# A change to a kernel

A Trainium2 kernel in Tile for eight cores. Each change is traced through the code before it is run; then its result is given, and at the end why.

## The inputs

From the reference program:

~~~python
D_MODEL = 1024
BATCH = 1
SEQ = 1024
DEPTH = 1
HEAD_DIM = 64
DIFF_HEADS = 4
DIFF_WIDTH = DIFF_HEADS * 2 * HEAD_DIM
NSA_HEADS = 8
NSA_KV_HEADS = 2
NSA_GROUP = NSA_HEADS // NSA_KV_HEADS
NSA_WIDTH = NSA_HEADS * HEAD_DIM
NSA_KV_WIDTH = NSA_KV_HEADS * HEAD_DIM
CMP_BLOCK = 32
CMP_STRIDE = 16
CMP_HIDDEN = 128
SEL_BLOCK = 64
SEL_TOPN = 16
WINDOW = 512
N_GATES = 3 * NSA_HEADS
Q_BLOCK = 128
SEL_Q_BLOCK = 32
MIX_WIDTH = DIFF_WIDTH + NSA_WIDTH
D_FF = -(-8 * D_MODEL // (3 * 256)) * 256
N_ALIBI = DIFF_HEADS + NSA_HEADS
LN_EPS = 1e-5
RMS_EPS = 1e-5
NEG_INF = -1e30
DEEPNORM_ALPHA = (2.0 * DEPTH) ** 0.25
DEEPNORM_BETA = (8.0 * DEPTH) ** -0.25
OFF_DQ = 0
OFF_DK = OFF_DQ + DIFF_WIDTH
OFF_DV = OFF_DK + DIFF_WIDTH
OFF_NQ = OFF_DV + DIFF_WIDTH
OFF_CK = OFF_NQ + NSA_WIDTH
OFF_CV = OFF_CK + NSA_KV_WIDTH
OFF_SK = OFF_CV + NSA_KV_WIDTH
OFF_SV = OFF_SK + NSA_KV_WIDTH
OFF_WK = OFF_SV + NSA_KV_WIDTH
OFF_WV = OFF_WK + NSA_KV_WIDTH
N_IN = OFF_G + N_GATES
~~~

## The kernel

This version passes the check below.

~~~python
import contextlib
import numpy as np
import ml_dtypes
import concourse.bass as bass
from concourse import mybir
from concourse.kernels.custom_comms.mesh import tile_mesh_alltoall_device
F32 = mybir.dt.float32
BF = mybir.dt.bfloat16
ACT = mybir.ActivationFunctionType
ALU = mybir.AluOpType
GROUPS = [list(range(8))]
ALPHA = 2.0 ** 0.25
NEG = float(np.float32(ml_dtypes.bfloat16(-1e30)))
DFF = 2816
OFF_DQ, OFF_DK, OFF_DV, OFF_NQ = 0, 512, 1024, 1536
OFF_CK, OFF_CV, OFF_SK, OFF_SV, OFF_WK, OFF_WV, OFF_G = 2048, 2176, 2304, 2432, 2560, 2688, 2816
def input_shard_spec():
    return {}
def _split3(a):
    a = a.astype(np.float64)
    out = []
    for _ in range(3):
        t = a.astype(ml_dtypes.bfloat16)
        out.append(t)
        a = a - t.astype(np.float64)
    return np.stack(out)
def _tables():
    slopes = (2.0 ** (-8.0 * (np.arange(12) + 1) / 12)).astype(np.float32).astype(np.float64)
    aux = np.ones((8, 2, 12, 1024), ml_dtypes.bfloat16)
    pos = np.arange(1024)
    for c in range(8):
        for k, sl in enumerate((slopes[c // 2], slopes[4 + c])):
            aux[c, k, 0:3] = _split3(-8 * sl * pos)
            aux[c, k, 9:12] = _split3(8 * sl * pos)
    n = np.arange(63)
    p, f = np.arange(128)[:, None], np.arange(128)[None, :]
    tri_a = np.where(f > p, NEG, 0.0)
    tri_c = np.where(f <= p, NEG, 0.0)
    eye = np.eye(128)
    cm = np.concatenate([eye, tri_a, tri_c], 1).astype(ml_dtypes.bfloat16)
    mc = np.where((16 * n + 31)[None, :] <= pos[:, None], 0.0, NEG)
    mc = mc.reshape(8, 128, 63).transpose(1, 0, 2).reshape(128, 504)
    ah = float(ml_dtypes.bfloat16(ALPHA))
    cm2 = np.concatenate([eye * ah, eye * (ALPHA - ah), mc], 1).astype(ml_dtypes.bfloat16)
    mcT = np.where((16 * n + 31)[:, None] <= pos[None, :], 0.0, -1e30).astype(ml_dtypes.bfloat16)
    return aux, cm, cm2, mcT
def kernel(tc, ins, outs):
    nc = tc.nc
    out = outs[0]
    PE, V, S, G, SP = nc.tensor, nc.vector, nc.scalar, nc.gpsimd, nc.sync
    aux_np, cm_np, cm2_np, mcT_np = _tables()
    aux_d = nc.inline_tensor(aux_np, name="tab_aux")
    cm_d = nc.inline_tensor(cm_np, name="tab_cm")
    cm2_d = nc.inline_tensor(cm2_np, name="tab_cm2")
    mcT_d = nc.inline_tensor(mcT_np, name="tab_mct")
    x, w_in = ins["x"], ins["w_in"]
    pid = nc.sync.partition_id()
    pid_v = nc.vector.partition_id()
    with contextlib.ExitStack() as es:
        cst = es.enter_context(tc.sbuf_pool(name="cst", bufs=1))
        p1s = contextlib.ExitStack()
        wk = p1s.enter_context(tc.sbuf_pool(name="a1", bufs=1))
        ps = es.enter_context(tc.psum_pool(name="ps", bufs=1))
        def big():
            return ps.tile([128, 1024], F32, name="big", tag="big", bufs=3)
        def sm(shape, dt=F32):
            return ps.tile(shape, dt, name="sm", tag="sm", bufs=2)
        chunks = [(c, min(512, DFF - c)) for c in range(0, DFF, 512)]
        wgu = [cst.tile([128, 2, 8, 512], BF, name="wgu%d" % i, tag="wgu%d" % i) for i in range(4)]
        w_o = cst.tile([128, 8, 1024], BF, name="w_o")
        cm = cst.tile([128, 384], BF, name="cm")
        ident, triA, triC = [cm[:, 128 * k:128 * k + 128] for k in range(3)]
        cm2 = cst.tile([128, 760], BF, name="cm2")
        alh, all_ = cm2[:, 0:128], cm2[:, 128:256]
        mc = cm2[:, 256:760].rearrange("p (i n) -> p i n", n=63)
        xo = cst.tile([128, 1024], BF, name="xo")
        subg = cst.tile([128, 1], BF, name="subg")
        lnc = cst.tile([128, 2, 8], BF, name="lnc")
        lam = cst.tile([128, 4], F32, name="lam")
        subgf = cst.tile([128, 1], F32, name="subgf")
        lncf = cst.tile([128, 2, 8], F32, name="lncf")
        mhalf = cst.tile([128, 8], F32, name="mhalf")
        snd_d = cst.tile([128, 8, 128], BF, name="snd_d")
        rcv_d = cst.tile([128, 8, 128], BF, name="rcv_d")
        snd_n = cst.tile([128, 8, 64], BF, name="snd_n")
        rcv_n = cst.tile([128, 8, 64], BF, name="rcv_n")
        xT = wk.tile([128, 8, 1024], BF, name="xT")
        wA = wk.tile([128, 8, 128], BF, name="wA")
        wB = wk.tile([128, 8, 128], BF, name="wB")
        wV = wk.tile([128, 8, 164], BF, name="wV")
        xs = [wk.tile([128, 4608], BF, name="x_sb", tag="PT", bufs=2)[:, 0:4096].rearrange("p (b d) -> p b d", b=4) for _ in range(2)]
        ksnd = wk.tile([64, 1024], BF, name="ksnd")
        vsnd = wk.tile([128, 8, 32], BF, name="vsnd")
        kall = wk.tile([64, 8, 1024], BF, name="kall")
        vall = wk.tile([128, 8, 8, 32], BF, name="vall")
        qD, kD = [wk.tile([128, 1024], BF, name=n) for n in ("qD", "kD")]
        dvx = wk.tile([128, 8, 129], BF, name="dvx")
        w1 = wk.tile([128, 2, 16, 128], BF, name="w1")
        w2 = wk.tile([128, 128], BF, name="w2")
        pe = wk.tile([32, 128], BF, name="pe")
        lqs = wk.tile([128, 4, 64], BF, name="lqs")
        ck2 = wk.tile([128, 2, 1024], BF, name="ck2")
        mcT = wk.tile([63, 1024], BF, name="mcT")
        qC, qN, kS, kW = [wk.tile([128, 1024], BF, name=n) for n in ("qC", "qN", "kS", "kW")]
        svx = wk.tile([128, 8, 65], BF, name="svx")
        wvx = wk.tile([128, 8, 65], BF, name="wvx")
        gt = wk.tile([128, 8, 3], F32, name="gt")
        xr = x[0, :, :].rearrange("(b p) d -> p b d", p=128)
        def ldx(b):
            SP.dma_start(out=xs[b // 4][:, b % 4:b % 4 + 2, :], in_=xr[:, b:b + 2, :])
        def ldw(dst, off, n):
            SP.dma_start(out=dst, in_=w_in[0, :, bass.ds(off, n)].rearrange("(k p) c -> p k c", p=128))
        grp, r, hd = pid // 4, pid % 4, pid // 2
        SP.dma_start(out=cm[:], in_=cm_d[:, :])
        ldx(0)
        ldx(2)
        ldw(wA[:, :, 0:64], pid * 64 + OFF_DQ, 64)
        ldw(wA[:, :, 64:128], pid * 64 + OFF_DK, 64)
        ldx(4)
        ldx(6)
        ldw(wB[:, :, 0:64], pid * 64 + OFF_NQ, 64)
        ldw(wB[:, :, 64:128], grp * 64 + r * 128 + (r // 3) * 128 + OFF_CK, 64)
        for t in (qD, kD, qN, kS, kW):
            V.memset(t[64:128, :], 0.0)
        for t, q0 in ((kD, 64), (kS, 64), (kW, 96)):
            G.memset(t[q0:q0 + 1, :], 1.0)
        G.memset(mhalf[:], -0.5)
        epsc = cst.tile([128, 1], F32, name="epsc")
        G.memset(epsc[:], 1e-5)
        G.memset(dvx[:, :, 128:129], 1.0)
        G.memset(svx[:, :, 64:65], 1.0)
        G.memset(wvx[:, :, 64:65], 1.0)
        for t, k, q in ((qD, 0, 0), (kD, 0, 6), (qN, 1, 0), (kS, 1, 6), (kW, 1, 6)):
            SP.dma_start(out=t[65:71, :], in_=aux_d[bass.ds(pid, 1), k, q:q + 6, :].rearrange("a r c -> (a r) c"))
        ldw(wV[:, :, 0:128], hd * 128 + OFF_DV, 128)
        ldw(wV[:, :, 128:160], grp * 64 + (r % 2) * 32 + (r // 2) * 256 + OFF_SV, 32)
        ldw(wV[:, :, 160:163], pid * 3 + OFF_G, 3)
        def ldcmp(k, nm):
            SP.dma_start(out=w2[:, 64 * k:64 * k + 64], in_=ins["cmp_w2_" + nm][0, :, :])
            SP.dma_start(out=pe[16 * k:16 * k + 16, :], in_=ins["cmp_pe_" + nm][0, :, :].rearrange("(c a) d -> c (a d)", a=2))
        ldcmp(0, "k")
        ldcmp(1, "v")
        SP.dma_start(out=w1[:, 0, :, :], in_=ins["cmp_w1_k"][0, :, :].rearrange("(c p) h -> p c h", p=128))
        SP.dma_start(out=cm2[:], in_=cm2_d[:, :])
        SP.dma_start(out=mcT[:], in_=mcT_d[:, :])
        SP.dma_start(out=xo[:], in_=x[0, bass.ds(pid * 128, 128), :])
        for k, nm in enumerate(("diff_lq1", "diff_lk1", "diff_lq2", "diff_lk2")):
            SP.dma_start(out=lqs[:, k, :], in_=ins[nm][0:1, :].to_broadcast([128, 64]))
        SP.dma_start(out=lnc[:, 0, :], in_=ins["ln1_g"][0, :].rearrange("(k p) -> p k", p=128))
        SP.dma_start(out=lnc[:, 1, :], in_=ins["ln1_b"][0, :].rearrange("(k p) -> p k", p=128))
        SP.dma_start(out=subg[:], in_=ins["diff_subln_g"][0, :].rearrange("(p a) -> p a", a=1))
        wor = ins["w_out"][0, :, :].rearrange("(k p) c -> p k c", p=128)
        wr = [ins[nm][0, :, :].rearrange("(k p) c -> p k c", p=128) for nm in ("w_gate", "w_up")]
        def gu(ci):
            c, n = chunks[ci]
            return [(wgu[ci][:, a, k:k + 4, 0:n], wr[a][:, k:k + 4, c:c + n]) for k in (0, 4) for a in range(2)]
        def first(ap):
            return ap[0:1, 0, 0:1]
        pieces = [(w1[:, 1, :, :], ins["cmp_w1_v"][0, :, :].rearrange("(c p) h -> p c h", p=128))]
        pieces += [(w_o[:, k:k + 2, :], wor[:, k:k + 2, :]) for k in range(0, 8, 2)]
        for ci in range(4):
            pieces += gu(ci)
        def feed(m):
            dst, src = pieces.pop(0)
            V.tensor_copy(first(dst), m[0:1, :])
            SP.dma_start(out=dst, in_=src)
        def xpose(b0):
            pt = big()[:].bitcast(BF).rearrange("p (b k t) -> p b k t", b=2, k=8)
            for b in (b0, b0 + 1):
                for k in range(8):
                    PE.transpose(pt[:, b - b0, k, :], xs[b // 4][:, b % 4, k * 128:(k + 1) * 128], ident)
                if b in (1, 3, 6):
                    S.copy(xT[:, :, b * 128:(b + 1) * 128], pt[:, b - b0, :, :])
                else:
                    V.tensor_copy(xT[:, :, b * 128:(b + 1) * 128], pt[:, b - b0, :, :])
        def projT(w, h, dsts):
            pt = big()
            for k in range(8):
                PE.matmul(pt[:, 0:512], lhsT=w[:, k, :], rhs=xT[:, k, h * 512:(h + 1) * 512], start=(k == 0), stop=(k == 7))
            for lo, dst, eng in dsts:
                o, i = dst[0:64, h * 512:(h + 1) * 512], pt[lo:lo + 64, 0:512]
                if eng == "v":
                    V.tensor_copy(o, i)
                else:
                    S.copy(o, i)
        def projV(b0, b1):
            pt = sm([128, 3, 163])
            for b in range(b0, b1):
                for k in range(8):
                    PE.matmul(pt[:, b - b0, :], lhsT=xT[:, k, b * 128:(b + 1) * 128], rhs=wV[:, k, 0:163], start=(k == 0), stop=(k == 7))
            m = b1 - b0
            V.tensor_copy(vsnd[:, b0:b1, :], pt[:, 0:m, 128:160])
            V.tensor_copy(dvx[:, b0:b1, 0:128], pt[:, 0:m, 0:128])
            S.activation(gt[:, b0:b1, :], pt[:, 0:m, 160:163], ACT.Exp, scale=-1.0)
        class Task:
            def __init__(s, qT, kT, mrow, i, win, PT, mcol):
                s.__dict__.update(locals())
                s.lo = max(0, i - 4) if win else 0
                s.n = (i - s.lo + 1) * 128
                s.far = win and i >= 4
            def p1(s):
                i, n = s.i, s.n
                q = s.qT[:, i * 128:(i + 1) * 128]
                sp = big()
                d = n - 128
                cuts = sorted({0, d, n} | ({128} if s.far else set()) | {c for c in range(0, n, 512)})
                for c, e in zip(cuts, cuts[1:]):
                    msk = triA if c == d else (triC if s.far and c == 0 else None)
                    PE.matmul(sp[:, c:e], lhsT=q, rhs=s.kT[:, s.lo * 128 + c:s.lo * 128 + e], start=True, stop=msk is None)
                    if msk is not None:
                        PE.matmul(sp[:, c:e], lhsT=ident, rhs=msk, start=False, stop=True)
                V.tensor_reduce(out=s.mcol, in_=sp[:, 0:n], axis=mybir.AxisListType.X, op=ALU.max, negate=True)
            def pm(s):
                mp = sm([128, 128])
                a, i = s.mrow, s.i
                PE.matmul(mp[a:a + 1, :], lhsT=s.mcol, rhs=ident, start=True, stop=True)
                S.copy(s.qT[a:a + 1, i * 128:(i + 1) * 128], mp[a:a + 1, :])
            def p2(s):
                i, n = s.i, s.n
                q = s.qT[:, i * 128:(i + 1) * 128]
                sp = big()
                for j in range(s.lo, i + 1):
                    o = sp[:, (j - s.lo) * 128:(j - s.lo + 1) * 128]
                    msk = triA if j == i else (triC if s.far and j == s.lo else None)
                    PE.matmul(o, lhsT=s.kT[:, j * 128:(j + 1) * 128], rhs=q, start=True, stop=msk is None)
                    if msk is not None:
                        PE.matmul(o, lhsT=msk, rhs=ident, start=False, stop=True)
                if s.PT is None:
                    s.PT = wk.tile([128, 1024], BF, name="pt", tag="pt", bufs=4)
                S.activation(s.PT[:, 0:n], sp[:, 0:n], ACT.Exp, scale=0.125)
            def pv(s, o, vx, dv):
                for j in range(s.lo, s.i + 1):
                    a = (j - s.lo) * 128
                    PE.matmul(o, lhsT=s.PT[:, a:a + 128], rhs=vx[:, j, 0:dv + 1], start=(j == s.lo), stop=(j == s.i))
        for b in (0, 2):
            xpose(b)
        projT(wA, 0, [(0, qD, "v"), (64, kD, "s")])
        for b in (4, 6):
            xpose(b)
        projT(wA, 1, [(0, qD, "v"), (64, kD, "s")])
        PTD = wk.tile([128, 4608], BF, name="PTD", tag="PT", bufs=2)
        mall = wk.tile([128, 3, 8], BF, name="mall")
        D, off = [], 0
        for i in range(8):
            D.append(Task(qD, kD, 64, i, False, PTD[:, off:off + (i + 1) * 128], mall[:, 0, i:i + 1]))
            off += (i + 1) * 128
        L = [Task(qN, kS, 64, i, False, None, mall[:, 1, i:i + 1]) for i in range(8)]
        W = [Task(qN, kW, 96, i, True, None, mall[:, 2, i:i + 1]) for i in range(8)]
        projT(wB, 0, [(64, ksnd, "v"), (0, qN, "s")])
        projT(wB, 1, [(64, ksnd, "v"), (0, qN, "s")])
        D[0].p1()
        D[1].p1()
        D[0].pm()
        D[1].pm()
        D[2].p1()
        projV(0, 3)
        D[0].p2()
        D[3].p1()
        D[2].pm()
        projV(3, 6)
        D[1].p2()
        D[3].pm()
        feed(D[3].mcol)
        D[4].p1()
        projV(6, 8)
        D[2].p2()
        with tc.collective(replica_groups=GROUPS, shared_outs=[kall[:], vall[:]], sems=2) as cc:
            i1 = cc.remote_dma_broadcast_einops(kall[:], ksnd[:], remote_sem=cc.sems[0], repeat="R p f -> S p R f")
            i2 = cc.remote_dma_broadcast_einops(vall[:].rearrange("p r b c -> p r (b c)"), vsnd[:].rearrange("p b c -> p (b c)"), remote_sem=cc.sems[1], repeat="R p f -> S p R f")
            cc.wait_inc(cc.sems[0], i1, acquire=[kall[:]])
            cc.wait_inc(cc.sems[1], i2, acquire=[vall[:]])
        G.tensor_copy(qC[0:64, :], qN[0:64, :])
        V.tensor_scalar(gt[:], gt[:], 1.0, None, op0=ALU.add)
        V.reciprocal(gt[:], gt[:])
        D[5].p1()
        for k in (4, 5, 6, 7):
            D[k].pm()
            D[k - 1].p2()
            if k + 2 < 8:
                D[k + 2].p1()
            if k >= 5:
                feed(D[k].mcol)
        gv = (pid_v // 4) * 4
        def share(dst, k, cut=0):
            V.tensor_copy(dst, kall[:, bass.ds(gv + k, 1), cut:1024].rearrange("p a t -> p (a t)"))
        share(kS[0:64, :], 2)
        share(kW[0:64, :], 3)
        for k in range(2):
            share(ck2[0:64, k, :], k)
            share(ck2[64:128, k, 0:1023], k, 1)
        rl = wk.tile([128, 8, 4], F32, name="rl")
        acc = wk.tile([128, 8, 64], F32, name="acc")
        def pvD(i):
            o = sm([128, 129])
            D[i].pv(o[:], dvx, 128)
            rr = rl[:, i, 0:1]
            V.reciprocal(rr, o[:, 128:129])
            V.tensor_scalar(snd_d[:, i, :], o[:, 0:128], rr, None, op0=ALU.mult)
        def pvN(i):
            o = sm([128, 2, 65])
            L[i].pv(o[:, 0, :], svx, 64)
            W[i].pv(o[:, 1, :], wvx, 64)
            rr = rl[:, i, 1:3]
            V.reciprocal(rr, o[:, :, 64])
            V.tensor_tensor(out=rr, in0=rr, in1=gt[:, i, 1:3], op=ALU.mult)
            V.scalar_tensor_tensor(out=acc[:, i, :], in0=o[:, 0, 0:64], scalar=rr[:, 0:1], in1=acc[:, i, :], op0=ALU.mult, op1=ALU.add)
            V.scalar_tensor_tensor(out=snd_n[:, i, :], in0=o[:, 1, 0:64], scalar=rr[:, 1:2], in1=acc[:, i, :], op0=ALU.mult, op1=ALU.add)
        st = {}
        def cmp_a():
            peT = wk.tile([128, 32], BF, name="peT")
            ptp = sm([128, 32], BF)
            PE.transpose(ptp[:], pe[:], ident[0:32, 0:32])
            V.tensor_copy(peT[:], ptp[:])
            hp = sm([128, 2, 64])
            for kv in range(2):
                cview = ck2[:, kv, :].rearrange("p (n l) -> p l n", l=16)
                for c in range(16):
                    l = 2 * c
                    PE.matmul(hp[:, kv, 0:63], lhsT=w1[:, kv, c, :], rhs=cview[:, l % 16, l // 16:l // 16 + 63], start=(c == 0), stop=(c == 15))
                for c in range(16):
                    PE.matmul(hp[:, kv, 63:64], lhsT=w1[:, kv, c, :], rhs=peT[:, 16 * kv + c:16 * kv + c + 1], start=(c == 0), stop=(c == 15))
            hs = wk.tile([128, 2, 64], F32, name="hs")
            V.tensor_copy(hs[:], hp[:])
            hx = wk.tile([128, 2, 63], F32, name="hx")
            V.tensor_tensor(out=hx[:], in0=hs[:, :, 0:63], in1=hs[:, :, 63:64].to_broadcast([128, 2, 63]), op=ALU.add)
            h2 = wk.tile([128, 2, 63], F32, name="h2")
            V.tensor_tensor(out=h2[:], in0=hx[:], in1=hx[:], op=ALU.mult)
            V.tensor_scalar(h2[:], h2[:], 0.044715, 1.0, op0=ALU.mult, op1=ALU.add)
            V.tensor_tensor(out=h2[:], in0=h2[:], in1=hx[:], op=ALU.mult)
            S.activation(h2[:], h2[:], ACT.Tanh, scale=float(np.sqrt(2.0 / np.pi)))
            V.tensor_scalar(h2[:], h2[:], 1.0, 0.5, op0=ALU.add, op1=ALU.mult)
            hh = wk.tile([128, 2, 63], BF, name="hh")
            V.tensor_tensor(out=hh[:], in0=h2[:], in1=hx[:], op=ALU.mult)
            st["hh"] = hh
        def cmp_b():
            hh = st["hh"]
            kcT = wk.tile([65, 63], BF, name="kcT")
            G.memset(kcT[64:65, :], 1.0)
            vc = wk.tile([63, 65], BF, name="vc")
            G.memset(vc[:, 64:65], 1.0)
            kp = sm([64, 2, 64])
            PE.matmul(kp[:, 0, 0:63], lhsT=w2[:, 0:64], rhs=hh[:, 0, :], start=True, stop=True)
            PE.matmul(kp[0:63, 1, :], lhsT=hh[:, 1, :], rhs=w2[:, 64:128], start=True, stop=True)
            V.tensor_copy(kcT[0:64, :], kp[:, 0, 0:63])
            V.tensor_copy(vc[:, 0:64], kp[0:63, 1, :])
            st["kcT"], st["vc"] = kcT, vc
            mC = wk.tile([128, 8], BF, name="mC")
            sp = sm([128, 8, 64])
            for i in range(8):
                PE.matmul(sp[:, i, 0:63], lhsT=ident, rhs=mc[:, i, :], start=True, stop=False)
                PE.matmul(sp[:, i, 0:63], lhsT=qC[0:64, i * 128:(i + 1) * 128], rhs=kcT[0:64, :], start=False, stop=True)
            V.tensor_reduce(out=mC[:], in_=sp[:, :, 0:63], axis=mybir.AxisListType.X, op=ALU.max, negate=True)
            st["mC"] = mC
        def cmp_c():
            mC, kcT, vc = st["mC"], st["kcT"], st["vc"]
            mp = big()
            for i in range(8):
                PE.matmul(mp[64:65, i * 128:(i + 1) * 128], lhsT=mC[:, i:i + 1], rhs=ident, start=True, stop=True)
            S.copy(qC[64:65, :], mp[64:65, :])
            PTc = wk.tile([63, 1024], BF, name="PTc")
            sp = big()
            for c in (0, 512):
                PE.matmul(sp[0:63, c:c + 512], lhsT=ident[0:63, 0:63], rhs=mcT[:, c:c + 512], start=True, stop=False)
                PE.matmul(sp[0:63, c:c + 512], lhsT=kcT[:], rhs=qC[0:65, c:c + 512], start=False, stop=True)
            S.activation(PTc[:], sp[0:63, :], ACT.Exp, scale=0.125)
            G.memset(PTc[:, 0:31], 0.0)
            st["PTc"] = PTc
        def cmp_d(i0):
            PTc, vc = st["PTc"], st["vc"]
            o = sm([128, 4, 65])
            for a in range(4):
                PE.matmul(o[:, a, :], lhsT=PTc[:, (i0 + a) * 128:(i0 + a + 1) * 128], rhs=vc[:], start=True, stop=True)
            rr = rl[:, i0:i0 + 4, 3:4]
            V.tensor_scalar(rr, o[:, :, 64:65], 1e-30, None, op0=ALU.max)
            V.reciprocal(rr, rr)
            V.tensor_tensor(out=rr, in0=rr, in1=gt[:, i0:i0 + 4, 0:1], op=ALU.mult)
            V.tensor_tensor(out=acc[:, i0:i0 + 4, :], in0=o[:, :, 0:64], in1=rr.to_broadcast([128, 4, 64]), op=ALU.mult)
        oT = cst.tile([128, 8, 128], BF, name="oT")
        def rms():
            lscr = wk.tile([128, 64], F32, name="lscr")
            for k in range(2):
                V.scalar_tensor_tensor(out=lscr[:], in0=lqs[:, 2 * k, :], scalar=1.0, in1=lqs[:, 2 * k + 1, :], op0=ALU.mult, op1=ALU.mult, accum_out=lam[:, k:k + 1])
            S.activation(lam[:, 0:2], lam[:, 0:2], ACT.Exp)
            V.tensor_tensor(out=lam[:, 2:3], in0=lam[:, 1:2], in1=lam[:, 0:1], op=ALU.subtract)
            V.tensor_scalar(lam[:, 3:4], lam[:, 2:3], -0.2, None, op0=ALU.add)
            V.tensor_scalar(subgf[:], subg[:], 0.8, None, op0=ALU.mult)
            V.tensor_copy(lncf[:], lnc[:])
            od = wk.tile([128, 4, 128], F32, name="od")
            rd = rcv_d[:].rearrange("p (h c) e -> p h c e", c=2)
            V.scalar_tensor_tensor(out=od[:], in0=rd[:, :, 1, :], scalar=lam[:, 3:4], in1=rd[:, :, 0, :], op0=ALU.mult, op1=ALU.add)
            ss = wk.tile([128, 4], F32, name="ss")
            sq = wk.tile([128, 128], F32, name="sq")
            for h in range(4):
                V.scalar_tensor_tensor(out=sq[:], in0=od[:, h, :], scalar=1.0, in1=od[:, h, :], op0=ALU.mult, op1=ALU.mult, accum_out=ss[:, h:h + 1])
            V.tensor_scalar(ss[:], ss[:], 1.0 / 128, 1e-5, op0=ALU.mult, op1=ALU.add)
            G.tensor_tensor(out=ss[:], in0=ss[:], in1=mhalf[:, 0:4], op=ALU.pow)
            odn = wk.tile([128, 4, 128], BF, name="odn")
            for h in range(4):
                V.tensor_scalar(odn[:, h, :], od[:, h, :], ss[:, h:h + 1], None, op0=ALU.mult)
            tp = sm([128, 4, 128], BF)
            for h in range(4):
                PE.transpose(tp[:, h, :], odn[:, h, :], ident)
            V.tensor_scalar(oT[:, 0:4, :], tp[:], subgf[:], None, op0=ALU.mult)
        seq = []
        for i in range(7, -1, -1):
            seq += [W[i], L[i]]
        for s in range(20):
            if s < 16:
                seq[s].p1()
            if s == 0:
                D[7].p2()
            if s < 8:
                pvD(s)
            if s == 7:
                tile_mesh_alltoall_device(tc, rcv_d[:], snd_d[:], replica_groups=GROUPS)
            if 1 <= s < 17:
                seq[s - 1].pm()
                if s <= 13:
                    feed(seq[s - 1].mcol)
            if s == 2:
                cmp_a()
            if s == 2:
                for dst, k in ((svx, 0), (wvx, 2)):
                    V.tensor_copy(dst[:, :, 0:64].rearrange("p b (a c) -> p b a c", a=2), vall[:, bass.ds(gv + k, 2), :, :].rearrange("p a b c -> p b a c"))
            if s == 3:
                cmp_b()
            if s == 4:
                cmp_c()
            if s == 5:
                cmp_d(0)
                cmp_d(4)
            if s == 14:
                rms()
            if 2 <= s < 18:
                seq[s - 2].p2()
            if s >= 5 and s % 2 == 1 and s - 5 < 16:
                pvN(7 - (s - 5) // 2)
        mix = big()
        for h in range(2):
            sl = slice(h * 512, (h + 1) * 512)
            PE.matmul(mix[:, sl], lhsT=alh, rhs=xo[:, sl], start=True, stop=False)
            PE.matmul(mix[:, sl], lhsT=all_, rhs=xo[:, sl], start=False, stop=False)
            for k in range(4):
                PE.matmul(mix[:, sl], lhsT=oT[:, k, :], rhs=w_o[:, k, sl], start=False, stop=False)
        tile_mesh_alltoall_device(tc, rcv_n[:], snd_n[:], replica_groups=GROUPS)
        dsq = cst.tile([128, 2], F32, name="dsq")
        S.activation(dsq[:, 0:1], mhalf[:, 0:1], ACT.Sqrt, scale=-1.0)
        for dst, src in pieces:
            G.tensor_copy(first(dst), snd_n[0:1, 0, 0:1])
            SP.dma_start(out=dst, in_=src)
        p1s.close()
        wk = es.enter_context(tc.sbuf_pool(name="a2", bufs=1, reuse_waits="tile"))
        wgu += [wk.tile([128, 2, 8, n], BF, name="wgu%d" % ci) for ci, n in ((4, 512), (5, 256))]
        w_d = [wk.tile([128, 4, 1024], BF, name="w_d%d" % i) for i in range(6)]
        lnr = wk.tile([128, 4, 1024], BF, name="lnr")
        for dst, src in gu(4):
            SP.dma_start(out=dst, in_=src)
        for k, nm in enumerate(("ln1_g", "ln1_b", "ln2_g", "ln2_b")):
            SP.dma_start(out=lnr[:, k, :], in_=ins[nm][0:1, :].to_broadcast([128, 1024]))
        wdr = ins["w_down"][0, :, :].rearrange("(k p) c -> p k c", p=128)
        def ldd(i):
            for k in range(4 * i, min(22, 4 * i + 4), 2):
                SP.dma_start(out=w_d[i][:, k % 4:k % 4 + 2, :], in_=wdr[:, k:k + 2, :])
        ldd(0)
        ldd(1)
        for dst, src in gu(5):
            SP.dma_start(out=dst, in_=src)
        for i in range(2, 6):
            ldd(i)
        tp = sm([128, 4, 128], BF)
        for h in range(4):
            PE.transpose(tp[:, h, :], rcv_n[:, 2 * h:2 * h + 2, :].rearrange("p a b -> p (a b)"), ident)
        V.tensor_copy(oT[:, 4:8, :], tp[:])
        st1 = wk.tile([128, 2, 6], F32, name="st1")
        for h in range(2):
            sl = slice(h * 512, (h + 1) * 512)
            for k in range(4, 8):
                PE.matmul(mix[:, sl], lhsT=oT[:, k, :], rhs=w_o[:, k, sl], start=False, stop=(k == 7))
            V.bn_stats(st1[:, h, :], mix[:, sl])
        def ln_finish(st, name):
            mv = wk.tile([128, 5], F32, name="mv" + name)
            V.bn_aggr(mv[:, 0:2], st[:].rearrange("p a b -> p (a b)"))
            S.activation(mv[:, 2:3], mv[:, 1:2], ACT.Sqrt, bias=epsc[:])
            V.reciprocal(mv[:, 3:4], mv[:, 2:3])
            V.scalar_tensor_tensor(out=mv[:, 4:5], in0=mv[:, 0:1], scalar=-1.0, in1=mv[:, 3:4], op0=ALU.mult, op1=ALU.mult)
            return mv, mv[:, 4:5]
        mv1, nmr1 = ln_finish(st1, "1")
        xn = wk.tile([128, 1024], BF, name="xn")
        x1T = wk.tile([128, 8, 128], BF, name="x1T")
        for q in range(4):
            sl = slice(q * 256, (q + 1) * 256)
            if q % 2 == 0:
                V.tensor_scalar(xn[:, sl], mix[:, sl], mv1[:, 0:1], mv1[:, 3:4], op0=ALU.subtract, op1=ALU.mult)
            else:
                S.activation(xn[:, sl], mix[:, sl], ACT.Identity, bias=nmr1, scale=mv1[:, 3:4])
        for h in range(2):
            tp = sm([128, 4, 128], BF)
            for k in range(4 * h, 4 * h + 4):
                PE.transpose(tp[:, k % 4, :], xn[:, k * 128:(k + 1) * 128], ident)
            for k in range(4 * h, 4 * h + 4):
                if k % 2 == 0:
                    V.tensor_scalar(x1T[:, k, :], tp[:, k % 4, :], lncf[:, 0, k:k + 1], lncf[:, 1, k:k + 1], op0=ALU.mult, op1=ALU.add)
                else:
                    S.activation(x1T[:, k, :], tp[:, k % 4, :], ACT.Identity, bias=lncf[:, 1, k:k + 1], scale=lncf[:, 0, k:k + 1])
        xra = wk.tile([128, 1024], F32, name="xra")
        G.tensor_tensor(out=xra[:], in0=xn[:], in1=lnr[:, 0, :], op=ALU.mult)
        G.tensor_tensor(out=xra[:], in0=xra[:], in1=lnr[:, 1, :], op=ALU.add)
        fo = big()
        hT = wk.tile([128, 22, 128], BF, name="hT")
        def down(k0, k1, c0, c1):
            for k in range(k0, k1):
                PE.matmul(fo[:, c0:c1], lhsT=hT[:, k, :], rhs=w_d[k // 4][:, k % 4, c0:c1], start=(k == 0), stop=(k == 21))
        for ci, (c, n) in enumerate(chunks):
            gu = big()
            for a in range(2):
                for k in range(8):
                    PE.matmul(gu[:, 512 * a:512 * a + n], lhsT=x1T[:, k, :], rhs=wgu[ci][:, a, k, 0:n], start=(k == 0), stop=(k == 7))
            sg = wk.tile([128, 512], BF, name="sg", tag="sg", bufs=2)
            S.activation(sg[:, 0:n], gu[:, 0:n], ACT.Silu)
            hh = wk.tile([128, 512], BF, name="hff", tag="hff", bufs=2)
            V.tensor_tensor(out=hh[:, 0:n], in0=sg[:, 0:n], in1=gu[:, 512:512 + n], op=ALU.mult)
            nb = n // 128
            tp = sm([128, 4, 128], BF)
            for b in range(nb):
                PE.transpose(tp[:, b, :], hh[:, b * 128:(b + 1) * 128], ident)
            V.tensor_copy(hT[:, ci * 4:ci * 4 + nb, :], tp[:, 0:nb, :])
            if ci >= 2:
                down(ci * 4 - 8, ci * 4 - 4, 0, 512)
                down(ci * 4 - 8, ci * 4 - 4, 512, 1024)
        S.activation(dsq[:, 1:2], mhalf[:, 0:1], ACT.Sqrt, scale=-1.0)
        y2 = wk.tile([128, 1024], F32, name="y2")
        st2 = wk.tile([128, 2, 6], F32, name="st2")
        for h in range(2):
            sl = slice(h * 512, (h + 1) * 512)
            down(16, 22, h * 512, (h + 1) * 512)
            V.scalar_tensor_tensor(out=y2[:, sl], in0=xra[:, sl], scalar=ALPHA, in1=fo[:, sl], op0=ALU.mult, op1=ALU.add)
            V.bn_stats(st2[:, h, :], y2[:, sl])
        mv2, nmr2 = ln_finish(st2, "2")
        z = wk.tile([128, 1024], BF, name="z")
        zt = wk.tile([128, 1024], F32, name="zt")
        zall = cst.tile([128, 8, 1024], BF, name="zall", tag="wgu0")
        for sl in (slice(0, 512), slice(512, 1024)):
            d0, d1 = sl.start, sl.start + 320
            V.scalar_tensor_tensor(out=zt[:, d0:d1], in0=y2[:, d0:d1], scalar=mv2[:, 0:1], in1=lnr[:, 2, d0:d1], op0=ALU.subtract, op1=ALU.mult)
            S.activation(zt[:, d1:sl.stop], y2[:, d1:sl.stop], ACT.Identity, bias=nmr2, scale=mv2[:, 3:4])
            V.scalar_tensor_tensor(out=z[:, d0:d1], in0=zt[:, d0:d1], scalar=mv2[:, 3:4], in1=lnr[:, 3, d0:d1], op0=ALU.mult, op1=ALU.add)
            G.tensor_tensor(out=zt[:, d1:sl.stop], in0=zt[:, d1:sl.stop], in1=lnr[:, 2, d1:sl.stop], op=ALU.mult)
            G.tensor_tensor(out=z[:, d1:sl.stop], in0=zt[:, d1:sl.stop], in1=lnr[:, 3, d1:sl.stop], op=ALU.add)
        with tc.collective(replica_groups=GROUPS, shared_outs=[zall[:]], sems=2) as cc:
            incs = []
            for h in range(2):
                sl = slice(h * 512, (h + 1) * 512)
                incs.append(cc.remote_dma_broadcast_einops(zall[:, :, sl], z[:, sl], remote_sem=cc.sems[h], repeat="R p f -> S p R f"))
            for h in range(2):
                cc.wait_inc(cc.sems[h], incs[h], acquire=[zall[:, :, h * 512:(h + 1) * 512]])
        for h in range(2):
            sl = slice(h * 512, (h + 1) * 512)
            nc.sync.dma_start(out=out[0, :, sl].rearrange("(r p) f -> p r f", p=128), in_=zall[:, :, sl])
~~~

## The check

Each version is built for the chip and then run in the instruction-level simulator with its race detector on. The run must end, and the outputs must be finite and agree with the reference within bounds. A version can fail by a data race, a semaphore race, a deadlock, NaN or inf, wrong values, a read of memory that it has not written, or a refusal by the build. The simulator fills memory that was never written with NaN and refuses most reads of bytes that still belong to an earlier tile. Tile gives a tile its slot at its first write; tiles of one tag take their slots in the order in which the code first writes them, while other ready work may be reordered; a deadlock over slots is found when the kernel is built.

## Change 1, to the kernel above

~~~diff
--- before.py
+++ after.py
@@ -42,7 +42,8 @@
     mc = mc.reshape(8, 128, 63).transpose(1, 0, 2).reshape(128, 504)
     ah = float(ml_dtypes.bfloat16(ALPHA))
     cm2 = np.concatenate([eye * ah, eye * (ALPHA - ah), mc], 1).astype(ml_dtypes.bfloat16)
-    mcT = np.where((16 * n + 31)[:, None] <= pos[None, :], 0.0, -1e30).astype(ml_dtypes.bfloat16)
+    n = np.arange(64)
+    mcT = np.where((16 * n + 31 + (n == 63) * 9999)[:, None] <= pos[None, :], 0.0, -1e30).astype(ml_dtypes.bfloat16)
     return aux, cm, cm2, mcT
 def kernel(tc, ins, outs):
     nc = tc.nc
@@ -100,8 +101,8 @@
         pe = wk.tile([32, 128], BF, name="pe")
         lqs = wk.tile([128, 4, 64], BF, name="lqs")
         ck2 = wk.tile([128, 2, 1024], BF, name="ck2")
-        mcT = wk.tile([63, 1024], BF, name="mcT")
-        qC, qN, kS, kW = [wk.tile([128, 1024], BF, name=n) for n in ("qC", "qN", "kS", "kW")]
+        mcT = wk.tile([128, 1024], BF, name="mcT")
+        qC, qS, qW, kS, kW = [wk.tile([128, 1024], BF, name=n) for n in ("qC", "qS", "qW", "kS", "kW")]
         svx = wk.tile([128, 8, 65], BF, name="svx")
         wvx = wk.tile([128, 8, 65], BF, name="wvx")
         gt = wk.tile([128, 8, 3], F32, name="gt")
@@ -114,23 +115,36 @@
         SP.dma_start(out=cm[:], in_=cm_d[:, :])
         ldx(0)
         ldx(2)
+        ldw(wB[:, :, 0:64], pid * 64 + OFF_NQ, 64)
+        ldw(wB[:, :, 64:128], grp * 64 + r * 128 + (r // 3) * 128 + OFF_CK, 64)
+        ldx(4)
+        ldx(6)
         ldw(wA[:, :, 0:64], pid * 64 + OFF_DQ, 64)
         ldw(wA[:, :, 64:128], pid * 64 + OFF_DK, 64)
-        ldx(4)
-        ldx(6)
-        ldw(wB[:, :, 0:64], pid * 64 + OFF_NQ, 64)
-        ldw(wB[:, :, 64:128], grp * 64 + r * 128 + (r // 3) * 128 + OFF_CK, 64)
-        for t in (qD, kD, qN, kS, kW):
+        for t in (qD, kD, qS, kS, kW, qC, qW):
             V.memset(t[64:128, :], 0.0)
-        for t, q0 in ((kD, 64), (kS, 64), (kW, 96)):
-            G.memset(t[q0:q0 + 1, :], 1.0)
+        G.memset(mcT[64:128, :], 0.0)
+        for t in (kD, kS, kW):
+            G.memset(t[64:65, :], 1.0)
+        mz = [wk.tile([128, 128], BF, name="mz%d" % i) for i in range(6)]
+        for t in mz:
+            G.memset(t[:], 0.0)
+        hh = wk.tile([128, 2, 128], BF, name="hh")
+        kcT = wk.tile([128, 128], BF, name="kcT")
+        vc = wk.tile([128, 65], BF, name="vc")
+        mC = wk.tile([128, 8], BF, name="mC")
+        G.memset(hh[:], 0.0)
+        G.memset(kcT[:], 0.0)
+        G.memset(kcT[64:65, 0:63], 1.0)
+        G.memset(vc[:, 64:65], 0.0)
+        G.memset(vc[0:64, 64:65], 1.0)
         G.memset(mhalf[:], -0.5)
         epsc = cst.tile([128, 1], F32, name="epsc")
         G.memset(epsc[:], 1e-5)
         G.memset(dvx[:, :, 128:129], 1.0)
         G.memset(svx[:, :, 64:65], 1.0)
         G.memset(wvx[:, :, 64:65], 1.0)
-        for t, k, q in ((qD, 0, 0), (kD, 0, 6), (qN, 1, 0), (kS, 1, 6), (kW, 1, 6)):
+        for t, k, q in ((qD, 0, 0), (kD, 0, 6), (qS, 1, 0), (kS, 1, 6), (kW, 1, 6), (qW, 1, 0)):
             SP.dma_start(out=t[65:71, :], in_=aux_d[bass.ds(pid, 1), k, q:q + 6, :].rearrange("a r c -> (a r) c"))
         ldw(wV[:, :, 0:128], hd * 128 + OFF_DV, 128)
         ldw(wV[:, :, 128:160], grp * 64 + (r % 2) * 32 + (r // 2) * 256 + OFF_SV, 32)
@@ -142,7 +156,7 @@
         ldcmp(1, "v")
         SP.dma_start(out=w1[:, 0, :, :], in_=ins["cmp_w1_k"][0, :, :].rearrange("(c p) h -> p c h", p=128))
         SP.dma_start(out=cm2[:], in_=cm2_d[:, :])
-        SP.dma_start(out=mcT[:], in_=mcT_d[:, :])
+        SP.dma_start(out=mcT[0:64, :], in_=mcT_d[:, :])
         SP.dma_start(out=xo[:], in_=x[0, bass.ds(pid * 128, 128), :])
         for k, nm in enumerate(("diff_lq1", "diff_lk1", "diff_lq2", "diff_lk2")):
             SP.dma_start(out=lqs[:, k, :], in_=ins[nm][0:1, :].to_broadcast([128, 64]))
@@ -169,10 +183,8 @@
             for b in (b0, b0 + 1):
                 for k in range(8):
                     PE.transpose(pt[:, b - b0, k, :], xs[b // 4][:, b % 4, k * 128:(k + 1) * 128], ident)
-                if b in (1, 3, 6):
-                    S.copy(xT[:, :, b * 128:(b + 1) * 128], pt[:, b - b0, :, :])
-                else:
-                    V.tensor_copy(xT[:, :, b * 128:(b + 1) * 128], pt[:, b - b0, :, :])
+                V.tensor_copy(xT[:, 0:5, b * 128:(b + 1) * 128], pt[:, b - b0, 0:5, :])
+                S.copy(xT[:, 5:8, b * 128:(b + 1) * 128], pt[:, b - b0, 5:8, :])
         def projT(w, h, dsts):
             pt = big()
             for k in range(8):
@@ -193,13 +205,17 @@
             V.tensor_copy(dvx[:, b0:b1, 0:128], pt[:, 0:m, 0:128])
             S.activation(gt[:, b0:b1, :], pt[:, 0:m, 160:163], ACT.Exp, scale=-1.0)
         class Task:
-            def __init__(s, qT, kT, mrow, i, win, PT, mcol):
+            cnt = ring = 0
+            def __init__(s, qT, kT, i, win, PT):
                 s.__dict__.update(locals())
                 s.lo = max(0, i - 4) if win else 0
                 s.n = (i - s.lo + 1) * 128
                 s.far = win and i >= 4
             def p1(s):
                 i, n = s.i, s.n
+                s.mz = mz[Task.cnt % 6]
+                s.mcol = s.mz[:, 64:65]
+                Task.cnt += 1
                 q = s.qT[:, i * 128:(i + 1) * 128]
                 sp = big()
                 d = n - 128
@@ -212,9 +228,9 @@
                 V.tensor_reduce(out=s.mcol, in_=sp[:, 0:n], axis=mybir.AxisListType.X, op=ALU.max, negate=True)
             def pm(s):
                 mp = sm([128, 128])
-                a, i = s.mrow, s.i
-                PE.matmul(mp[a:a + 1, :], lhsT=s.mcol, rhs=ident, start=True, stop=True)
-                S.copy(s.qT[a:a + 1, i * 128:(i + 1) * 128], mp[a:a + 1, :])
+                i = s.i
+                PE.matmul(mp[:], lhsT=s.mz[:], rhs=ident, start=True, stop=True)
+                S.copy(s.qT[64:65, i * 128:(i + 1) * 128], mp[64:65, :])
             def p2(s):
                 i, n = s.i, s.n
                 q = s.qT[:, i * 128:(i + 1) * 128]
@@ -226,68 +242,35 @@
                     if msk is not None:
                         PE.matmul(o, lhsT=msk, rhs=ident, start=False, stop=True)
                 if s.PT is None:
-                    s.PT = wk.tile([128, 1024], BF, name="pt", tag="pt", bufs=4)
+                    s.PT = PTN[:, Task.ring % 4 * 1024:Task.ring % 4 * 1024 + 1024]
+                    Task.ring += 1
                 S.activation(s.PT[:, 0:n], sp[:, 0:n], ACT.Exp, scale=0.125)
             def pv(s, o, vx, dv):
                 for j in range(s.lo, s.i + 1):
                     a = (j - s.lo) * 128
                     PE.matmul(o, lhsT=s.PT[:, a:a + 128], rhs=vx[:, j, 0:dv + 1], start=(j == s.lo), stop=(j == s.i))
-        for b in (0, 2):
-            xpose(b)
-        projT(wA, 0, [(0, qD, "v"), (64, kD, "s")])
-        for b in (4, 6):
-            xpose(b)
-        projT(wA, 1, [(0, qD, "v"), (64, kD, "s")])
+        evB = [(64, ksnd, "v"), (0, qS, "s")]
+        evA = [(0, qD, "s"), (64, kD, "v")]
+        xpose(0)
+        xpose(2)
+        projT(wB, 0, evB)
+        xpose(4)
+        xpose(6)
+        projT(wB, 1, evB)
+        projT(wA, 0, evA)
+        projT(wA, 1, evA)
         PTD = wk.tile([128, 4608], BF, name="PTD", tag="PT", bufs=2)
-        mall = wk.tile([128, 3, 8], BF, name="mall")
+        PTN = wk.tile([128, 4608], BF, name="PTN", tag="PT", bufs=2)
         D, off = [], 0
         for i in range(8):
-            D.append(Task(qD, kD, 64, i, False, PTD[:, off:off + (i + 1) * 128], mall[:, 0, i:i + 1]))
+            D.append(Task(qD, kD, i, False, PTD[:, off:off + (i + 1) * 128]))
             off += (i + 1) * 128
-        L = [Task(qN, kS, 64, i, False, None, mall[:, 1, i:i + 1]) for i in range(8)]
-        W = [Task(qN, kW, 96, i, True, None, mall[:, 2, i:i + 1]) for i in range(8)]
-        projT(wB, 0, [(64, ksnd, "v"), (0, qN, "s")])
-        projT(wB, 1, [(64, ksnd, "v"), (0, qN, "s")])
-        D[0].p1()
-        D[1].p1()
-        D[0].pm()
-        D[1].pm()
-        D[2].p1()
-        projV(0, 3)
-        D[0].p2()
-        D[3].p1()
-        D[2].pm()
-        projV(3, 6)
-        D[1].p2()
-        D[3].pm()
-        feed(D[3].mcol)
-        D[4].p1()
-        projV(6, 8)
-        D[2].p2()
-        with tc.collective(replica_groups=GROUPS, shared_outs=[kall[:], vall[:]], sems=2) as cc:
-            i1 = cc.remote_dma_broadcast_einops(kall[:], ksnd[:], remote_sem=cc.sems[0], repeat="R p f -> S p R f")
-            i2 = cc.remote_dma_broadcast_einops(vall[:].rearrange("p r b c -> p r (b c)"), vsnd[:].rearrange("p b c -> p (b c)"), remote_sem=cc.sems[1], repeat="R p f -> S p R f")
-            cc.wait_inc(cc.sems[0], i1, acquire=[kall[:]])
-            cc.wait_inc(cc.sems[1], i2, acquire=[vall[:]])
-        G.tensor_copy(qC[0:64, :], qN[0:64, :])
-        V.tensor_scalar(gt[:], gt[:], 1.0, None, op0=ALU.add)
-        V.reciprocal(gt[:], gt[:])
-        D[5].p1()
-        for k in (4, 5, 6, 7):
-            D[k].pm()
-            D[k - 1].p2()
-            if k + 2 < 8:
-                D[k + 2].p1()
-            if k >= 5:
-                feed(D[k].mcol)
-        gv = (pid_v // 4) * 4
+        seq = list(D)
+        for i in range(7, -1, -1):
+            seq += [Task(qS, kS, i, False, None), Task(qW, kW, i, True, None)]
+        st = {}
         def share(dst, k, cut=0):
             V.tensor_copy(dst, kall[:, bass.ds(gv + k, 1), cut:1024].rearrange("p a t -> p (a t)"))
-        share(kS[0:64, :], 2)
-        share(kW[0:64, :], 3)
-        for k in range(2):
-            share(ck2[0:64, k, :], k)
-            share(ck2[64:128, k, 0:1023], k, 1)
         rl = wk.tile([128, 8, 4], F32, name="rl")
         acc = wk.tile([128, 8, 64], F32, name="acc")
         def pvD(i):
@@ -298,19 +281,21 @@
             V.tensor_scalar(snd_d[:, i, :], o[:, 0:128], rr, None, op0=ALU.mult)
         def pvN(i):
             o = sm([128, 2, 65])
-            L[i].pv(o[:, 0, :], svx, 64)
-            W[i].pv(o[:, 1, :], wvx, 64)
+            seq[22 - 2 * i].pv(o[:, 0, :], svx, 64)
+            seq[23 - 2 * i].pv(o[:, 1, :], wvx, 64)
             rr = rl[:, i, 1:3]
             V.reciprocal(rr, o[:, :, 64])
             V.tensor_tensor(out=rr, in0=rr, in1=gt[:, i, 1:3], op=ALU.mult)
             V.scalar_tensor_tensor(out=acc[:, i, :], in0=o[:, 0, 0:64], scalar=rr[:, 0:1], in1=acc[:, i, :], op0=ALU.mult, op1=ALU.add)
             V.scalar_tensor_tensor(out=snd_n[:, i, :], in0=o[:, 1, 0:64], scalar=rr[:, 1:2], in1=acc[:, i, :], op0=ALU.mult, op1=ALU.add)
-        st = {}
-        def cmp_a():
+        def cmp_1():
             peT = wk.tile([128, 32], BF, name="peT")
             ptp = sm([128, 32], BF)
             PE.transpose(ptp[:], pe[:], ident[0:32, 0:32])
             V.tensor_copy(peT[:], ptp[:])
+            st["peT"] = peT
+        def cmp_2():
+            peT = st["peT"]
             hp = sm([128, 2, 64])
             for kv in range(2):
                 cview = ck2[:, kv, :].rearrange("p (n l) -> p l n", l=16)
@@ -327,54 +312,50 @@
             V.tensor_tensor(out=h2[:], in0=hx[:], in1=hx[:], op=ALU.mult)
             V.tensor_scalar(h2[:], h2[:], 0.044715, 1.0, op0=ALU.mult, op1=ALU.add)
             V.tensor_tensor(out=h2[:], in0=h2[:], in1=hx[:], op=ALU.mult)
-            S.activation(h2[:], h2[:], ACT.Tanh, scale=float(np.sqrt(2.0 / np.pi)))
+            st["hx"], st["h2"] = hx, h2
+        def cmp_3():
+            S.activation(st["h2"][:], st["h2"][:], ACT.Tanh, scale=float(np.sqrt(2.0 / np.pi)))
+        def cmp_4():
+            hx, h2 = st["hx"], st["h2"]
             V.tensor_scalar(h2[:], h2[:], 1.0, 0.5, op0=ALU.add, op1=ALU.mult)
-            hh = wk.tile([128, 2, 63], BF, name="hh")
-            V.tensor_tensor(out=hh[:], in0=h2[:], in1=hx[:], op=ALU.mult)
-            st["hh"] = hh
-        def cmp_b():
-            hh = st["hh"]
-            kcT = wk.tile([65, 63], BF, name="kcT")
-            G.memset(kcT[64:65, :], 1.0)
-            vc = wk.tile([63, 65], BF, name="vc")
-            G.memset(vc[:, 64:65], 1.0)
-            kp = sm([64, 2, 64])
-            PE.matmul(kp[:, 0, 0:63], lhsT=w2[:, 0:64], rhs=hh[:, 0, :], start=True, stop=True)
-            PE.matmul(kp[0:63, 1, :], lhsT=hh[:, 1, :], rhs=w2[:, 64:128], start=True, stop=True)
-            V.tensor_copy(kcT[0:64, :], kp[:, 0, 0:63])
-            V.tensor_copy(vc[:, 0:64], kp[0:63, 1, :])
-            st["kcT"], st["vc"] = kcT, vc
-            mC = wk.tile([128, 8], BF, name="mC")
+            V.tensor_tensor(out=hh[:, :, 0:63], in0=h2[:], in1=hx[:], op=ALU.mult)
+        def cmp_5():
+            kp = sm([128, 2, 64])
+            PE.matmul(kp[:, 0, 0:63], lhsT=w2[:], rhs=hh[:, 0, 0:63], start=True, stop=True)
+            PE.matmul(kp[:, 1, :], lhsT=hh[:, 1, :], rhs=w2[:, 64:128], start=True, stop=True)
+            V.tensor_copy(kcT[0:64, 0:63], kp[0:64, 0, 0:63])
+            V.tensor_copy(vc[:, 0:64], kp[:, 1, :])
+        def cmp_6():
             sp = sm([128, 8, 64])
             for i in range(8):
                 PE.matmul(sp[:, i, 0:63], lhsT=ident, rhs=mc[:, i, :], start=True, stop=False)
-                PE.matmul(sp[:, i, 0:63], lhsT=qC[0:64, i * 128:(i + 1) * 128], rhs=kcT[0:64, :], start=False, stop=True)
+                PE.matmul(sp[:, i, 0:63], lhsT=qC[:, i * 128:(i + 1) * 128], rhs=kcT[:, 0:63], start=False, stop=True)
             V.tensor_reduce(out=mC[:], in_=sp[:, :, 0:63], axis=mybir.AxisListType.X, op=ALU.max, negate=True)
-            st["mC"] = mC
-        def cmp_c():
-            mC, kcT, vc = st["mC"], st["kcT"], st["vc"]
+        def cmp_7():
             mp = big()
             for i in range(8):
                 PE.matmul(mp[64:65, i * 128:(i + 1) * 128], lhsT=mC[:, i:i + 1], rhs=ident, start=True, stop=True)
             S.copy(qC[64:65, :], mp[64:65, :])
-            PTc = wk.tile([63, 1024], BF, name="PTc")
+        def cmp_8():
+            PTc = wk.tile([128, 1024], BF, name="PTc")
             sp = big()
             for c in (0, 512):
-                PE.matmul(sp[0:63, c:c + 512], lhsT=ident[0:63, 0:63], rhs=mcT[:, c:c + 512], start=True, stop=False)
-                PE.matmul(sp[0:63, c:c + 512], lhsT=kcT[:], rhs=qC[0:65, c:c + 512], start=False, stop=True)
-            S.activation(PTc[:], sp[0:63, :], ACT.Exp, scale=0.125)
-            G.memset(PTc[:, 0:31], 0.0)
+                PE.matmul(sp[:, c:c + 512], lhsT=ident, rhs=mcT[:, c:c + 512], start=True, stop=False)
+                PE.matmul(sp[:, c:c + 512], lhsT=kcT[:], rhs=qC[:, c:c + 512], start=False, stop=True)
+            S.activation(PTc[:], sp[:], ACT.Exp, scale=0.125)
+            V.memset(PTc[:, 0:31], 0.0)
             st["PTc"] = PTc
-        def cmp_d(i0):
-            PTc, vc = st["PTc"], st["vc"]
-            o = sm([128, 4, 65])
-            for a in range(4):
-                PE.matmul(o[:, a, :], lhsT=PTc[:, (i0 + a) * 128:(i0 + a + 1) * 128], rhs=vc[:], start=True, stop=True)
-            rr = rl[:, i0:i0 + 4, 3:4]
-            V.tensor_scalar(rr, o[:, :, 64:65], 1e-30, None, op0=ALU.max)
-            V.reciprocal(rr, rr)
-            V.tensor_tensor(out=rr, in0=rr, in1=gt[:, i0:i0 + 4, 0:1], op=ALU.mult)
-            V.tensor_tensor(out=acc[:, i0:i0 + 4, :], in0=o[:, :, 0:64], in1=rr.to_broadcast([128, 4, 64]), op=ALU.mult)
+        def cmp_9():
+            for i0 in (0, 4):
+                PTc = st["PTc"]
+                o = sm([128, 4, 65])
+                for a in range(4):
+                    PE.matmul(o[:, a, :], lhsT=PTc[:, (i0 + a) * 128:(i0 + a + 1) * 128], rhs=vc[:], start=True, stop=True)
+                rr = rl[:, i0:i0 + 4, 3:4]
+                V.tensor_scalar(rr, o[:, :, 64:65], 1e-30, None, op0=ALU.max)
+                V.reciprocal(rr, rr)
+                V.tensor_tensor(out=rr, in0=rr, in1=gt[:, i0:i0 + 4, 0:1], op=ALU.mult)
+                V.tensor_tensor(out=acc[:, i0:i0 + 4, :], in0=o[:, :, 0:64], in1=rr.to_broadcast([128, 4, 64]), op=ALU.mult)
         oT = cst.tile([128, 8, 128], BF, name="oT")
         def rms():
             lscr = wk.tile([128, 64], F32, name="lscr")
@@ -401,40 +382,46 @@
             for h in range(4):
                 PE.transpose(tp[:, h, :], odn[:, h, :], ident)
             V.tensor_scalar(oT[:, 0:4, :], tp[:], subgf[:], None, op0=ALU.mult)
-        seq = []
-        for i in range(7, -1, -1):
-            seq += [W[i], L[i]]
-        for s in range(20):
-            if s < 16:
-                seq[s].p1()
-            if s == 0:
-                D[7].p2()
-            if s < 8:
-                pvD(s)
-            if s == 7:
-                tile_mesh_alltoall_device(tc, rcv_d[:], snd_d[:], replica_groups=GROUPS)
-            if 1 <= s < 17:
-                seq[s - 1].pm()
-                if s <= 13:
-                    feed(seq[s - 1].mcol)
-            if s == 2:
-                cmp_a()
-            if s == 2:
-                for dst, k in ((svx, 0), (wvx, 2)):
-                    V.tensor_copy(dst[:, :, 0:64].rearrange("p b (a c) -> p b a c", a=2), vall[:, bass.ds(gv + k, 2), :, :].rearrange("p a b c -> p b a c"))
-            if s == 3:
-                cmp_b()
-            if s == 4:
-                cmp_c()
-            if s == 5:
-                cmp_d(0)
-                cmp_d(4)
-            if s == 14:
-                rms()
-            if 2 <= s < 18:
-                seq[s - 2].p2()
-            if s >= 5 and s % 2 == 1 and s - 5 < 16:
-                pvN(7 - (s - 5) // 2)
+        def exchange():
+            with tc.collective(replica_groups=GROUPS, shared_outs=[kall[:], vall[:]], sems=2) as cc:
+                i1 = cc.remote_dma_broadcast_einops(kall[:], ksnd[:], remote_sem=cc.sems[0], repeat="R p f -> S p R f")
+                i2 = cc.remote_dma_broadcast_einops(vall[:].rearrange("p r b c -> p r (b c)"), vsnd[:].rearrange("p b c -> p (b c)"), remote_sem=cc.sems[1], repeat="R p f -> S p R f")
+                cc.wait_inc(cc.sems[0], i1, acquire=[kall[:]])
+                cc.wait_inc(cc.sems[1], i2, acquire=[vall[:]])
+            G.tensor_copy(qC[0:64, :], qS[0:64, :])
+            G.tensor_copy(qW[0:64, :], qS[0:64, :])
+        def ext_k():
+            share(kS[0:64, :], 2)
+            share(kW[0:64, :], 3)
+            for k in range(2):
+                share(ck2[0:64, k, :], k)
+                share(ck2[64:128, k, 0:1023], k, 1)
+        def ext_v():
+            for dst, k in ((svx, 0), (wvx, 2)):
+                V.tensor_copy(dst[:, :, 0:64].rearrange("p b (a c) -> p b a c", a=2), vall[:, bass.ds(gv + k, 2), :, :].rearrange("p a b c -> p b a c"))
+        def a2a_d():
+            tile_mesh_alltoall_device(tc, rcv_d[:], snd_d[:], replica_groups=GROUPS)
+        def gates():
+            V.tensor_scalar(gt[:], gt[:], 1.0, None, op0=ALU.add)
+            V.reciprocal(gt[:], gt[:])
+        gv = (pid_v // 4) * 4
+        extra = {1: [lambda: projV(0, 3)], 2: [lambda: projV(3, 6)], 3: [lambda: projV(6, 8), exchange], 4: [gates, cmp_1],
+                 6: [ext_k], 7: [cmp_2], 8: [ext_v, cmp_3], 9: [cmp_4, cmp_5], 10: [cmp_6], 11: [cmp_7], 12: [cmp_8], 13: [cmp_9, a2a_d], 21: [rms]}
+        for k in range(29):
+            if k < 24:
+                seq[k].p1()
+            if 1 <= k < 25:
+                seq[k - 1].pm()
+                if 4 <= k < 22 and len(pieces) > 4:
+                    feed(seq[k - 1].mcol)
+            if 2 <= k < 26:
+                seq[k - 2].p2()
+            for f in extra.get(k, ()):
+                f()
+            if 5 <= k < 13:
+                pvD(k - 5)
+            if k >= 13 and k % 2 == 1 and k - 13 < 16:
+                pvN(7 - (k - 13) // 2)
         mix = big()
         for h in range(2):
             sl = slice(h * 512, (h + 1) * 512)
~~~

### Trace

1. The hunks, in order.
- `_tables`: `mcT` goes from 63 to 64 rows, with row 63 always masked.
- Tiles: `mcT` becomes [128, 1024]; `qN` is replaced by `qS` and `qW`.
- Loads: `wB` comes before `wA`. Memsets change. New tiles are `mz0..5`, `hh`, `kcT`, `vc`, `mC`, the last four moved out of the cmp functions. Aux rows are also loaded for `qW`.
- `mcT` DMA now goes to rows 0:64.
- `xpose`: both V and S evacuate each block, split 5/3 over k.
- `Task`: `mrow` and `mall` go; `mz` has six entries; PT is a four-part ring inside `PTN`.
- Projections are reordered; `PTN` takes tag `PT`; one list `seq` of 24 tasks.
- cmp is split into `cmp_1..9`, with 128-row operands.
- One 29-trip loop with the `extra` table.

2. Mask table. `n = np.arange(64)` follows the line building `cm2`, so `mc` still has 63 columns and `.transpose(1, 0, 2).reshape(128, 504)` holds. Row 63 compares 1008+31+9999 with at most 1023, so all of it is -1e30. The DMA fills rows 0:64 and `G.memset(mcT[64:128, :], 0.0)` the rest. All 128 rows are written.

3. Do the padded rows in `cmp_8` leak into the result? `kcT` is zeroed, row 64 gets 1 in columns 0:63, and rows 0:64 columns 0:63 come from `kp`. Output row 63 is -1e30 plus 0, so its Exp is 0. Output rows 64..127 are 0 plus zero columns of `kcT`, so Exp gives 1. In `cmp_9` those rows meet `vc[64:128]`: columns 0:64 come from `kp[:, 1, :]`, whose row m is `hh[:, 1, m]` times w2, and `hh` beyond 62 is zero. Column 64 is zeroed over all rows and set to 1 only in 0:64. Contributions are 1·0 and, in row 63, 0·1. Nothing leaks.

4. Fully masked queries, 0..30: `mC` is 1e30, row 64 of `qC` becomes 1e30, and real rows give -1e30+1e30 = 0. Columns 63..127 of `kcT` row 64 are 0, so no 1e30 enters there. `V.memset(PTc[:, 0:31], 0.0)` then clears them; the sum is 0 and `1e-30` keeps the reciprocal finite.

5. `cmp_6` contracts 128 rows of `qC`: rows 0:64 from `G.tensor_copy(qC[0:64, :], qS[0:64, :])`, rows 64:128 from the V memset. `kcT` row 64 is 1, but `qC` row 64 is still 0, since `cmp_7` writes it afterwards. The score is the old one.

6. `cmp_5`: `lhsT=w2[:]` makes 128 output rows, of which 64..127 are unused. The second matmul starts a group in the same bank after the first has completed. As the Trainium skill's PSUM page says, `first_mm` clears bits, not data; the first result survives for `kp[0:64, 0, 0:63]`.

7. `xpose` puts a V read and an S read on one PSUM bank: 8×128×2 B = 2048 B per block. That pairing raises `PSUM_COLLISION` when unordered. Both reads are of the one tile `pt`, and Tile serialises same-bank accesses by two engines within a tensor. The cost is time only. Ranges 0:5 and 5:8 cover all k.

8. Max path. `p1` number c uses `mz[c % 6]`, writing column 64; all six are zeroed in full first. `pm` one trip later makes `mp` row 64 the transposed column and all other rows 0, and copies `mp[64:65, :]` to row 64. Entry 0 is rewritten at trip 6, while its last reader, `pm`, is at trip 1; Tile holds the write for that read. `feed` passes `mcol`, partition 0, one element: the old shape.

9. Can an L task's row 64 disturb a W task, now that both use row 64? L uses `qS`, W uses `qW`. `qW` gets rows 0:64 from the G copy, 64:128 from the memset and 65:71 from aux index 1; `kW` gets 1 in row 64 and its aux. Each task reads its own 128 columns, with row 64 zero at `p1` and filled before `p2`. Row 96 is zero now on both sides.

10. Tag `PT`, bufs=2: first writes in order are x_sb 0, x_sb 1, `PTD` (trip 2), `PTN` (trip 10, `seq[8].p2`). Both x_sb tiles have their last reads in `xpose`, before the loop. No slot cycle arises. `PTD` needs 36·128 = 4608 columns, exactly its width.

11. The ring: `seq[8]` takes part 0, 9 part 1, 10 part 2, 11 part 3 (trip 13). `pvN(7)` is written at trip 13 and reads parts 0 and 1 through `seq[8]`, `seq[9]`. `seq[12]` reuses part 0 at trip 14, after that read. At trip 15 `seq[13]` takes part 1 and `pvN(6)` reads 2 and 3; at 16 `seq[14]` takes part 2. Last: `seq[22]`, `seq[23]` at trips 24 and 25, `pvN(0)` at 27. No live part is overwritten in code order, and write-after-read is tracked.

12. Order of writers and readers in the loop.
- `projV` at 1, 2, 3, then `exchange` at 3 with `vsnd` complete; `gates` at 4 after all of `gt`.
- `ext_v` at 8 precedes `pvN` at 13.
- `cmp_2` needs `w1[:, 1]`, the first piece, fed at trip 4.
- `pvD(0)` at 5 follows `p2` at 2; `pvD(7)` at 12 follows `p2` at 9; `a2a_d` at 13 has all `snd_d`; `rms` at 21 follows it.
- `cmp_9` at 13 writes `acc` before `pvN(7)`, since extras run first.

13. Feeds: 21 pieces, trips 4..20 take 17, and `len(pieces) > 4` stops there. The old count was 4+13 = 17, so the four left for the G loop are the same. `w_o` is complete.

14. Names. `hh` is rebound later in the FFN loop, but `cmp_4` and `cmp_5` run before that and never assign it. `gv`, `st`, `PTN`, `seq` are bound before the loop calls the functions. No `qN`, `L`, `W` or `mall` remains in the printed lines.

15. Space and PSUM slots. The `pt` tag's 4×2 KiB goes; `qW` adds 2 KiB, `mz` 1.5 KiB and small tiles under 1 KiB, so a1 shrinks. Every `big` or `sm` tile in the loop is consumed within its own function; `mix` comes after. In-order allocation cannot cycle over 3 and 2 slots.

16. Evacuations in `projT`: V moves `pt[64:128]` to `kD[0:64]`, a single PSUM input, the form used for `ksnd`. S writes `qD` and `qS` from partition 0. These are legal.

17. Weighing: no fault was found. The riskiest new access is `PTc` rows 64..127 holding 1, closed by `G.memset(vc[:, 64:65], 0.0)` and the zeroed `hh`; next is the shared-bank read in `xpose`, closed by Tile's serialising within one tensor. The forecast is that the version passes.

Verdict before the run: it passes the check (chance of passing: 88 in 100).

### Result

The version passed the check.

## Why change 1 passed

A near version read memory that it had not written, or went out of bounds:

~~~text
concourse.bass_interp.WorkerFailure: Worker process crashed during simulation: 1 (exit code 1), 2 (exit code 1), 3 (exit code 1), 4 (exit code 1), 5 (exit code 1), 6 (exit code 1), 7 (exit code 1), 8 (exit code 1)
Worker 1 raised RuntimeError: Attempt to read data for sbuf tensor acc_354 (id: 65) accessed memory that's uninitialized
(The other workers' errors are in this exception's `raised`, and on stderr.)
~~~

From that version to this one:

~~~diff
--- before.py
+++ after.py
@@ -43,5 +43,6 @@
     ah = float(ml_dtypes.bfloat16(ALPHA))
     cm2 = np.concatenate([eye * ah, eye * (ALPHA - ah), mc], 1).astype(ml_dtypes.bfloat16)
-    mcT = np.where((16 * n + 31)[:, None] <= pos[None, :], 0.0, -1e30).astype(ml_dtypes.bfloat16)
+    n = np.arange(64)
+    mcT = np.where((16 * n + 31 + (n == 63) * 9999)[:, None] <= pos[None, :], 0.0, -1e30).astype(ml_dtypes.bfloat16)
     return aux, cm, cm2, mcT
 def kernel(tc, ins, outs):
@@ -123,5 +124,4 @@
         for t in (qD, kD, qS, kS, kW, qC, qW):
             V.memset(t[64:128, :], 0.0)
-        G.memset(mcT[32:64, :], 0.0)
         G.memset(mcT[64:128, :], 0.0)
         for t in (kD, kS, kW):
@@ -137,5 +137,6 @@
         G.memset(kcT[:], 0.0)
         G.memset(kcT[64:65, 0:63], 1.0)
-        G.memset(vc[:, 64:65], 1.0)
+        G.memset(vc[:, 64:65], 0.0)
+        G.memset(vc[0:64, 64:65], 1.0)
         G.memset(mhalf[:], -0.5)
         epsc = cst.tile([128, 1], F32, name="epsc")
@@ -156,5 +157,5 @@
         SP.dma_start(out=w1[:, 0, :, :], in_=ins["cmp_w1_k"][0, :, :].rearrange("(c p) h -> p c h", p=128))
         SP.dma_start(out=cm2[:], in_=cm2_d[:, :])
-        SP.dma_start(out=mcT[0:63, :], in_=mcT_d[:, :])
+        SP.dma_start(out=mcT[0:64, :], in_=mcT_d[:, :])
         SP.dma_start(out=xo[:], in_=x[0, bass.ds(pid * 128, 128), :])
         for k, nm in enumerate(("diff_lq1", "diff_lk1", "diff_lq2", "diff_lk2")):
@@ -406,5 +407,5 @@
         gv = (pid_v // 4) * 4
         extra = {1: [lambda: projV(0, 3)], 2: [lambda: projV(3, 6)], 3: [lambda: projV(6, 8), exchange], 4: [gates, cmp_1],
-                 6: [ext_k], 8: [cmp_2], 9: [ext_v, cmp_3], 10: [cmp_4, cmp_5], 11: [cmp_6], 12: [cmp_7], 13: [cmp_8], 14: [cmp_9, a2a_d], 21: [rms]}
+                 6: [ext_k], 7: [cmp_2], 8: [ext_v, cmp_3], 9: [cmp_4, cmp_5], 10: [cmp_6], 11: [cmp_7], 12: [cmp_8], 13: [cmp_9, a2a_d], 21: [rms]}
         for k in range(29):
             if k < 24:
~~~

The schedule could most easily have broken at `acc`. Only `cmp_9` creates its contents, through `V.tensor_tensor(out=acc[:, i0:i0 + 4, :], ...)` for `i0` 0 and 4. `pvN(i)` reads `acc[:, i, :]` as `in1`. The first `pvN` runs at trip 13: `7 - (13 - 13) // 2` is 7. In this version `extra` holds `13: [cmp_9, a2a_d]`, and `for f in extra.get(k, ()):` stands above `pvN` in the loop body, so both halves of `acc` are written in code before `pvN(7)` reads block 7.

The near version had `13: [cmp_8], 14: [cmp_9, a2a_d]`. Its `pvN(7)` at trip 13 read `acc` one trip before any writer. Its message names `acc_354` as `uninitialized`, which fits that line alone. Dependencies follow the code's order, so a later write cannot serve an earlier read. The rule comes from the code's order and the message.

The near version's all-ones `vc[:, 64:65]` and its unmasked row 63 would also have inflated the compressed denominator: `PTc` is 1 there. That was not reached, so it is not run; here the zeros in rows 64 to 127 of that column and the masked row 63 remove it.

On a chip. No chip run of this version is shown, and a pass in the simulator leaves that open.

The trace in hindsight. The forecast was right. Step 12 decided it: "`cmp_9` at 13 writes `acc` before `pvN(7)`, since extras run first" is exactly the order that the near version lacked. Steps 2 and 3 also closed the padding risk that the near version carried unseen. Step 17 named the `PTc` padding as the riskiest access, while the one shown to fail nearby is `acc`. The pass settles, for the simulator, the shared-bank reads in `xpose`, the ring and the slot order. Recounted: 21 pieces, 17 feeds, 4608 columns, trips 13 to 27 for `pvN`.

To carry over. When a change moves producers and consumers into a trip-numbered table, find the consumer's first trip and check that the producer stands earlier in code, including the order inside that one trip.
